# A change to a kernel

A Trainium2 kernel in raw Bass. Each change is traced through the code before it is run; then its result is given, and at the end why.

## The inputs

From the reference program:

~~~python
D_MODEL = 1024
BATCH = 1
SEQ = 512
DEPTH = 2
CHUNK = 64
Q_BLOCK = 128
HEAD_DIM = 64
N_HEADS_DIFF = 4
DIFF_V_DIM = 2 * HEAD_DIM
N_HEADS_SB = 8
N_HEADS_FOX = 8
W_DIFF = N_HEADS_DIFF * DIFF_V_DIM
W_SB = N_HEADS_SB * HEAD_DIM
W_FOX = N_HEADS_FOX * HEAD_DIM
D_MIX = W_DIFF + W_SB + W_FOX
ROT_DIM = HEAD_DIM // 4
ROPE_THETA = 500000.0
NORM_EPS = 1e-6
IN_SPLITS = [W_DIFF, W_DIFF, W_DIFF, W_DIFF,
             W_SB, W_SB, W_SB, W_SB,
             W_FOX, W_FOX, W_FOX, W_FOX,
             N_HEADS_FOX]
D_IN = sum(IN_SPLITS)
GRID_W = 64
CTX_LEN = 256
N_MIXERS = 4
EPS = 1e-6
NEG_INF = -1e30
F32 = jnp.float32
HY_ORDER = 2
HY_SHORT = 3
HY_EMB = 33
HY_FFN = 64
HY_FAST_DECAY = 0.3
HY_SLOW_DECAY = 1.5
HY_TARGET = 1e-2
HY_SHIFT = 0.05
SW_HQ = 16
SW_HKV = 4
SW_REP = SW_HQ // SW_HKV
SW_HD = 64
SW_WINDOW = 128
SW_BLOCK = SW_WINDOW
ROPE_BASE = 10000.0
GD_H = 8
GD_DK = 128
GD_DV = 128
GD_QK = GD_H * GD_DK
GD_V = GD_H * GD_DV
GD_CONV = 3
GD_CHUNK = 64
def setup_inputs(seed=0):
    out = dict(first_inputs(seed))
    for name, value in second_inputs(seed + 1).items():
        if name != "x":
            out[name + "_2"] = value
    return out
def setup_inputs(seed=0):
    import zlib
    import numpy as np
    out = dict(_drawn_inputs(seed))
    spreads = {}
    factors = {'diff_subln': 3.566,
     'ctx_2': 4.753,
     'ada_b_2': 3.944,
     'norm1_w_2': 8.0,
     'norm2_w_2': 39.707,
     'final_norm_w_2': 8.675,
     'hy_b_in_2': 7.938,
     'hy_short_b_2': 7.566,
     'hy_ffn_b1_2': 5.915,
     'hy_ffn_b2_2': 4.331,
     'hy_sin_freq_2': 8.0,
     'hy_b_out_2': 64.0,
     'sw_sink_2': 8.0}
    for name, (base, spread) in spreads.items():
        noise = np.random.default_rng([zlib.crc32(name.encode()), seed]).standard_normal(out[name].shape)
        drawn = base * np.exp(spread * noise) if base else spread * noise
        out[name] = jnp.asarray(drawn.astype(out[name].dtype))
    for name, factor in factors.items():
        out[name] = (out[name] * factor).astype(out[name].dtype)
    return out
~~~

## The kernel

This version passes the check below. Parts that the changes do not touch are left out, as marked.

~~~python
from contextlib import ExitStack
import math
import numpy as np
import concourse.bass as bass
from concourse import mybir
F32 = mybir.dt.float32
BF16 = mybir.dt.bfloat16
ALU = mybir.AluOpType
ACT = mybir.ActivationFunctionType
AX_X = mybir.AxisListType.X
P = 128
D = 1024
KD = D // P
T = 512
TC = 256
DEPTH = 2
# ... lines 17 to 23 left out
WSLOTS = 6
WCH = 2048
LAYER_COLS = {}
GLOBAL_COLS = {}
def _cols(table, spec):
    at = 0
    for name, n in spec:
        table[name] = (at, n)
        at += n
    return at
N_LV = _cols(LAYER_COLS, [("g_pre", KD), ("g_post", KD), ("subln", 1), ("lam_vec", 4), ("f_bias", 1),
                          ("lam_init", 1), ("one_minus", 1), ("ada_b", 48)])
# ... lines 36 to 42 stand in the diff
    i, j = np.arange(P)[:, None], np.arange(P)[None, :]
    m = lambda ok: np.where(ok, 0.0, NEG).astype(np.float32)
    c["masks"] = np.concatenate([m(j // 64 <= i // 64), m(j < i), m(j <= i), m(j >= i)], axis=1)
    inv = np.float32(500000.0) ** (-np.arange(0, 16, 2, dtype=np.float32) / np.float32(16))
    ang = (np.arange(T, dtype=np.float32)[:, None] * inv[None, :]).astype(np.float32)
    cos, sin = np.cos(ang).T, np.sin(ang).T
    rc, rs = np.ones((64, T), np.float32), np.zeros((64, T), np.float32)
# ... lines 50 to 58 left out
    inv = np.float32(10000.0) ** (-np.arange(16, dtype=np.float32) / np.float32(16))
    ang = np.concatenate([row[:, None] * inv, col[:, None] * inv], axis=-1).astype(np.float32)
    cos, sin = np.cos(ang).T, np.sin(ang).T
    perm = np.zeros((64, 64), np.float32)
    for a in range(32):
# ... lines 64 to 84 stand in the diff
        fw_ = (fr * w).astype(np.float32)
# ... lines 86 to 92 stand in the diff
    c["pair"] = pair
    c["iota"] = np.broadcast_to(np.arange(CAP_L, dtype=np.float32), (P, CAP_L)).copy()
    return c
class Map:
    def __init__(self, at=0):
        self.at = at
    def take(self, n):
        a = self.at
        self.at += n
        return a
class Engine:
# ... lines 104 to 106 left out
        self.last = None
        self.phase = 0
        self.loop = None
    def mark(self, sem=None):
        sem = sem or f"{self.name}_step"
        self.counts[sem] = self.counts.get(sem, 0) + 1
        self.last = (self.sems[sem], self.counts[sem])
        return self.sems[sem]
# ... lines 115 to 117 left out
        self.last = None
# ... lines 119 to 122 left out
def end_phase(A):
    if A.last:
        A.e.wait_ge(*A.last)
    A.e.sem_inc(A.sems["arrived"], 1)
    A.e.wait_ge(A.sems["phase_open"], A.opened())
    A.e.sem_inc(A.sems["resumed"], 1)
def open_next_phase(A):
    A.e.wait_ge(A.sems["arrived"], 3)
    first, last = A.sems["_range"]
    A.e.sem_clear(range(first, last + 1))
    A.e.sem_inc(A.sems["phase_open"], 1)
def nth(who, t):
    return sum(1 for x in who[:t + 1] if x == who[t])
PHASE_SEMS = ["arrived", "pe_step", "act_step", "dve_step", "pool_step",
              "const_in", "const2_in", "psum_full", "act_out", "dve_out", "squares", "squares_v", "stat", "rstd", "scaled", "h_ready",
# ... lines 138 to 144 stand in the diff
        S["phase_open"] = ctx.enter_context(nc.semaphore("phase_open"))
        S["resumed"] = ctx.enter_context(nc.semaphore("resumed"))
        for i in range(WSLOTS):
            S[f"w_in{i}"] = ctx.enter_context(nc.semaphore(f"w_in{i}"))
        S["w_used"] = ctx.enter_context(nc.semaphore("w_used"))
# ... lines 150 to 158 left out
        XT_, CT_, HT_, W_ = total.take(KD * T), total.take(KD * TC), total.take(KD * (T + TC)), total.take(WSLOTS * WCH)
        ID_, ON_, GV_, LV_, LS_, MOD_ = (total.take(P), total.take(P), total.take(N_GV), total.take(N_LV),
# ... lines 161 to 167 left out
        ps = ctx.enter_context(nc.psum_tensor("ps", [P, 8, 512], F32))
        def v(at, *dims, p=P, p0=0):
            n = int(np.prod(dims))
            x = M[p0:p0 + p, at:at + n]
            if len(dims) == 2:
                x = x.rearrange("p (a b) -> p a b", b=dims[1])
            if len(dims) == 3:
                x = x.rearrange("p (a b c) -> p a b c", b=dims[1], c=dims[2])
            return x
# ... lines 177 to 182 left out
        IDENT, ONES = v(ID_, P), v(ON_, P)
        MISC = v(MISC_, 96)
# ... lines 185 to 188 left out
        def gv(name, i=0, n=1, p=P):
            at = GV_ + GLOBAL_COLS[name][0] + i
            return M[0:p, at:at + n]
        def lv(name, i=0, n=1, p=P):
            at = LV_ + LAYER_COLS[name][0] + i
            return M[0:p, at:at + n]
        def mod(layer, which, k, side):
            at = MOD_ + layer * 96 + (which * KD + k) * 2 + side
# ... lines 197 to 200 left out
        mm = nc.tensor.matmul
        tr = nc.tensor.transpose
        act = nc.scalar.activation
        tt, ts, stt = nc.vector.tensor_tensor, nc.vector.tensor_scalar, nc.vector.scalar_tensor_tensor
        class Stream:
# ... lines 206 to 219 left out
            def load(self, src):
                s = self.n % WSLOTS
                self.e.wait_ge(S["w_used"], self.number(1))
                self.e.dma_start(v(W_ + s * WCH, WCH), src).then_inc(S[f"w_in{s}"], 16)
                self.n += 1
# ... lines 225 to 241 left out
                self.e.sem_inc(S["w_used"], halves)
                self.n += halves
        N_HYB = 2 * (12 + 12 + 3)
        EB = 8
# ... lines 246 to 310 left out
        SMALL = MISC[:, 32:96]
        HK = [(kind, which, t) for kind in range(3) for which in "qkvg" for t in range(4)]
# ... lines 313 to 466 left out
            mm(ps[:, 7, :], PERM, rope_tile(r), start=True, stop=True).then_inc(A.mark("e_ready"), 1)
# ... lines 468 to 572 left out
                    nc.vector.tensor_copy(QT[:, h, :], ps[:, 6 + hh % 2, :]).then_inc(A.mark("o_out"), 1)
# ... lines 574 to 692 left out
                nc.vector.tensor_copy(YS[:, b, :], ps[:, b, :]).then_inc(A.mark("a_ready"), 1)
# ... lines 694 to 704 left out
        def act_mod_norm(A, n, sq, rs, layer, which, turn, bank=7):
            L, X, H = side(n)
            act_norm(A, X, sq, rs, L, bank, turn)
            for k in range(KD):
                A.e.wait_ge(S["scaled"], (turn - 1) * KD + k + 1)
                act(H[:, k, :], H[:, k, :], ACT.Identity, bias=mod(layer, which, k, n)).then_inc(A.mark("h_ready"), 1)
        def dve_mod_norm(A, n, sq, rs, layer, which, norm, turn):
            L, X, H = side(n)
            sc = v(MOD_ + layer * 96, 48, 2)[:, (which + 1) * KD:(which + 2) * KD, n]
            g = MISC[:, 40:48]
            dve_squares(A, X, sq)
            stt(g, sc, 1.0, gv(norm, layer * KD, KD), ALU.add, ALU.mult).then_inc(A.mark(), 1)
            dve_recip(A, rs, turn)
            for k in range(KD):
# ... lines 719 to 770 stand in the diff
                    A.e.wait_ge(S["dve_out"], j - 1)
                if j == 0:
                    A.e.wait_ge(S["d_ready"], 1)
# ... lines 774 to 787 stand in the diff
                    s = st.get()
                if j >= 4:
                    A.e.wait_ge(S["act_out"], j - 3)
                for k in range(KD):
# ... lines 792 to 795 left out
                    if k == 0 and j % 4 == 0 and j:
                        m.then_inc(S["w_used"], 2)
# ... lines 798 to 821 stand in the diff
                ts(n, n, -MAGIC, None, ALU.add).then_inc(A.mark(), 1)
                A.e.wait_ge(*A.last)
                stt(x, n, -PI2_HI, x, ALU.mult, ALU.add).then_inc(A.mark(), 1)
                A.e.wait_ge(*A.last)
                stt(x, n, -PI2_LO, x, ALU.mult, ALU.add).then_inc(A.mark(), 1)
# ... lines 827 to 832 stand in the diff
                nc.vector.memset(u[:, L + 1:L + 2], 0.0).then_inc(A.mark("d_ready" if u is y.UT[1] else None), 1)
            for j in range(24):
                u, o = y.UT[j % 2], y.U3[:, j, :]
                A.e.wait_ge(S["act_out"], j + 1)
                ts(o, u[:, 1:L + 1], gv("hy_sw", 24 + j), gv("hy_sb", j), ALU.mult, ALU.add).then_inc(A.mark(), 1)
                A.e.wait_ge(*A.last)
# ... lines 839 to 960 stand in the diff
                if b % 4 == 0:
                    s = st.get()
                for k in range(KD):
                    m = mm(ps[:, b, 0:L], Wc[s][:, k, (b % 4) * P:(b % 4 + 1) * P], src[:, k, :],
                           start=(k == 0), stop=(k == KD - 1))
                    if k == 0 and b == 4:
                        m.then_inc(S["w_used"], 2)
                m.then_inc(A.mark("psum_full"), 1)
# ... lines 969 to 972 left out
        def dve_proj_out(A, n, tmp, layer, bias):
            L, X, _ = side(n)
            for b in range(KD):
                A.e.wait_ge(S["psum_full"], b + 1)
                g = mod(layer, 2, b, n)
                if bias:
                    ts(tmp, ps[:, b, 0:L], gv(bias, b), g, ALU.add, ALU.mult).then_inc(A.mark(), 1)
                    A.e.wait_ge(*A.last)
                    tt(X[:, b, :], X[:, b, :], tmp, ALU.add).then_inc(A.mark(), 1)
                    A.e.wait_ge(*A.last)
                else:
                    stt(X[:, b, :], ps[:, b, 0:L], g, X[:, b, :], ALU.mult, ALU.add).then_inc(A.mark(), 1)
            end_phase(A)
# ... lines 986 to 988 left out
        em.at = B_
# ... lines 990 to 1017 left out
        def act_moe_a(A, m_):
# ... lines 1019 to 1026 left out
            for z, n in enumerate(m_.sides):
                L, _, t0 = m_.side(n)[0:3]
                A.e.wait_ge(S["psum_full"], z + 1)
                act(LOGITS[:, t0 * P:t0 * P + L], ps[0:16, 4 + z, 0:L], ACT.Copy).then_inc(A.mark("act_out"), 1)
            for z, n in enumerate(m_.sides):
                L, _, t0 = m_.side(n)[0:3]
# ... lines 1033 to 1039 left out
        def pe_moe_a(A, m_):
            for z, n in enumerate(m_.sides):
                L, _, H = side(n)
                pe_norm(A, SQM(L), L, 7, z + 1)
            A.e.wait_ge(S["const_in"], 32)
            for z, n in enumerate(m_.sides):
                L, _, H = side(n)
# ... lines 1047 to 1051 left out
            for z, n in enumerate(m_.sides):
                L, _, _ = side(n)
# ... lines 1054 to 1218 left out
                nc.vector.tensor_copy(o, i).then_inc(A.mark("dve_out"), 1)
# ... lines 1220 to 1355 left out
                nc.vector.tensor_copy(m_.XS[e % 2], src).then_inc(A.mark("a_ready"), 1)
# ... lines 1357 to 1457 left out
        def pe_sw_a(A, st):
            pe_norm(A, SQW(T), T, 7, 1)
            for j, (w, n, t) in enumerate(SWT):
                L, _, H = side(n)
# ... lines 1462 to 1603 left out
        def dve_sw_c(A):
            def evac_o(gi):
# ... lines 1606 to 1608 left out
                src = ps[h:h + 64, 7, :].rearrange("p (a b q) -> p a b q", a=2, b=2)
# ... lines 1610 to 1649 left out
        def act_final(A):
            act_norm(A, XT, v(AR_, KD, T), v(AR_ + 4096, T), T, 7, 1)
            for k in range(0, KD, 2):
                A.e.wait_ge(S["a_ready"], k + 2)
                A.e.dma_start(out[:, k:k + 2, :], HTL[:, k:k + 2, :]).then_inc(S["stored"], 16)
            A.e.wait_ge(S["stored"], 16 * KD // 2)
        def dve_final(A):
            dve_squares(A, XT, v(AR_, KD, T))
            dve_recip(A, v(AR_ + 4096, T), 1)
# ... lines 1659 to 1665 stand in the diff
        @block.sync
        def _(sp):
# ... lines 1668 to 1676 left out
            with sp.Fori(0, DEPTH) as l:
                st.enter(l, N_HYB)
                wi, wo, wa = (a[n][bass.ds(l, 1)] for n in ("w_in", "w_out", "ada_w_2"))
                for c in range(12):
                    for w in (wi, wa):
                        for half in range(2):
                            st.load(w[:, 2 * c + half].rearrange("o p n -> (o p) n"))
# ... lines 1684 to 1692 stand in the diff
            for c in range(6):
                st.load(a["sw_w_in_2"][c])
# ... lines 1695 to 1698 left out
        def _(e):
            A = Engine(e, "pe", S)
            st = Stream(e)
            e.sem_inc(S["w_used"], WSLOTS)
# ... lines 1703 to 1713 left out
            A.e.wait_ge(S["a_ready"], 2)
# ... lines 1715 to 1722 left out
            A.leave(DEPTH)
            st.leave(DEPTH)
# ... lines 1725 to 1733 stand in the diff
            pe_sw_c(A)
            pe_proj_out(A, st, OS, T)
# ... lines 1736 to 1738 left out
        def _(e):
# ... lines 1740 to 1756 left out
            e.dma_start(CT, a["ctx"]).then_inc(S["const_in"], 16)
            e.wait_ge(S["const_in"], 16)
# ... lines 1759 to 1767 stand in the diff
            act_sw_c(A)
            end_phase(A)
# ... lines 1770 to 1772 left out
        def _(e):
# ... lines 1774 to 1788 left out
                dve_hyb_out(A)
            A.leave(DEPTH)
# ... lines 1791 to 1800 stand in the diff
            dve_proj_out(A, 0, None, 1, None)
            moe(MOES[1])
            dve_final(A)
        @block.gpsimd
        def _(e):
            A = Engine(e, "pool", S)
            open_next_phase(A)
# ... lines 1808 to 1814 stand in the diff
                    open_next_phase(A)
                with e.Fori(0, TURNS) as i:
# ... lines 1817 to 1821 left out
def pack_vectors(inp):
    f = lambda x: np.asarray(x, np.float32)
    col = lambda x: f(x).reshape(-1, P).T
    def short(x):
        x = f(x)
        o = np.zeros((P, x.shape[-1]), np.float32)
        o[:x.shape[0]] = x
        return o
# ... lines 1830 to 1838 left out
        lvs.append(np.concatenate([parts[n] for n in LAYER_COLS], axis=1))
# ... lines 1840 to 1843 left out
    one0 = np.zeros((P, 1), np.float32)
    one0[0] = 1
    dft = lambda L: np.concatenate([np.where(one0 > 0, 1.0, 2.0) / (2 * L), np.full((P, 1), 2.0) / (2 * L)], axis=1)
    g = {
        "c": cc, "pick": pick,
        "norm1": np.concatenate([col(inp["norm1_w_2"][l]) for l in range(2)], axis=1),
        "norm2": np.concatenate([col(inp["norm2_w_2"][l]) for l in range(2)], axis=1),
# ... lines 1851 to 1859 stand in the diff
            np.ascontiguousarray(np.concatenate(lvs, axis=1), dtype=np.float32))
WEIGHTS = ["hy_ffn_w1_2", "hy_ffn_w2_2", "hy_ffn_w3_2", "hy_filter_bias_2", "moe_router_2"]
# ... lines 1862 to 1871 left out
    for at, (x, y, cx, cy) in enumerate(((g, u, 0, 0), (g, u, 1, 1), (d, d, 0, 1))):
        for half in range(2):
# ... lines 1874 to 1877 left out
def prepare(inputs):
    gvec, lvec = pack_vectors(inputs)
    arrays = {n: np.ascontiguousarray(np.asarray(inputs[n])) for n in WEIGHTS}
    f = lambda n: np.asarray(inputs[n], np.float32)
    w_in = f("w_in")
# ... lines 1883 to 1885 left out
    arrays["ada_w_2"] = np.ascontiguousarray(
        f("ada_w_2").reshape(DEPTH, KD, P, 3, WCH).transpose(0, 3, 1, 2, 4).reshape(DEPTH, 3 * KD, P, WCH))
    for n in ("hy_w_in_2", "hy_w_out_2", "sw_w_in_2", "sw_w_out_2"):
# ... lines 1889 to 1894 stand in the diff
    for n, x in shape_constants().items():
        arrays["k_" + n] = np.ascontiguousarray(x)
    return arrays
def kernel(**inputs):
    import concourse.bacc as bacc
    from concourse.bass_utils import run_bass_kernel_spmd
    arrays = prepare(inputs)
# ... lines 1902 to 1908 left out
~~~

## The check

Each version is built for the chip and then run in the instruction-level simulator with its race detector on. The run must end, and the outputs must be finite and agree with the reference within bounds. A version can fail by a data race, a semaphore race, a deadlock, NaN or inf, wrong values, a read of memory that it has not written, or a refusal by the build. The simulator fills memory that was never written with NaN and refuses most reads of bytes that still belong to an earlier tile. The race detector takes semaphore waits and drains, with what follows from them, as order. Queue order serves between TensorE's matmuls and transposes, except in the row-tile case below; on another engine it does not order a compute instruction's write after an earlier compute instruction's read, whatever the distance. It also counts as data races, when nothing orders them, two engines on one PSUM bank and 32-partition quadrant, reads included; two matmuls from different row tiles of one tiling mode into one bank and quadrant; and two Pool instructions in which different Q7 cores both read or both write the same 16 partitions, the cores being counted from each operand's start partition. A wait on an engine's compute instruction covers its earlier compute instructions. Most reads of SBUF or PSUM bytes last written under another tensor's name are refused, padding included.

## Change 1, to the kernel above

~~~diff
--- before.py
+++ after.py
@@ -36,7 +36,7 @@
 N_GV = _cols(GLOBAL_COLS, [("c", 2 * KD), ("pick", 2), ("norm1", 2 * KD), ("norm2", 2 * KD), ("final", KD),
                            ("hy_b_in", 24), ("hy_sw", 72), ("hy_sb", 24), ("hy_b_out", KD),
                            ("ffn_b1", 1), ("ffn_b2", 1), ("freq", 2), ("sink", 16),
-                           ("not0", 1), ("is0", 1), ("dft_l", 2), ("dft_c", 2)])
+                           ("dft_l", 2), ("dft_c", 2)])
 def shape_constants():
     c = {}
     c["ident"] = np.eye(P, dtype=np.float32)
@@ -64,21 +64,19 @@
         perm[a, a + 32] = perm[a + 32, a] = 1
     c["axial"] = np.concatenate([two(np.concatenate([cos, cos])), two(np.concatenate([-sin, sin])), blk(perm)],
                                 axis=1).astype(np.float32)
-    f = np.arange(T)
-    th = 2 * np.pi * ((f[:, None] * f[None, :]) % (2 * T)) / (2 * T)
     tiled = lambda a: a.reshape(-1, P, a.shape[1]).transpose(1, 0, 2).reshape(P, -1)
-    c["dft"] = np.concatenate([tiled(np.cos(th)), tiled(-np.sin(th))], axis=1).astype(np.float32)
     for n, L in (("l", T), ("c", TC)):
-        t = np.arange(L)
-        g = np.arange(P)
-        th = 2 * np.pi * ((t[:, None] * g[None, :]) % (2 * L)) / (2 * L)
-        fw = -np.sin(th)
-        fw[:, 0] = np.where(t % 2, -1.0, 1.0)
-        ny = np.zeros((L, P))
-        ny[:, 0] = 2 * fw[:, 0]
-        c[f"fs0_{n}"] = tiled(fw).astype(np.float32)
-        c[f"gs0_{n}"] = np.ascontiguousarray(fw.T).astype(np.float32)
-        c[f"nyq_{n}"] = tiled(ny).astype(np.float32)
+        half = L // 2
+        even, odd, t, s = 2 * np.arange(half), 2 * np.arange(half) + 1, np.arange(half), np.arange(half + 1)
+        turn = lambda f, x: 2 * np.pi * ((x[:, None] * f[None, :]) % (4 * L)) / (4 * L)
+        fwd = [np.cos(turn(even, 2 * t + 1)), np.cos(turn(odd, 2 * t + 1)),
+               np.sin(turn(even, 2 * t + 1)), np.sin(turn(odd, 2 * t + 1))]
+        fwd[2][:, 0] = np.where(t % 2, -1.0, 1.0)
+        inv = [np.cos(turn(2 * s, even)), np.cos(turn(2 * s, odd)), np.sin(turn(2 * s, even)), np.sin(turn(2 * s, odd))]
+        inv[2][0] = 0.0
+        c[f"fwd_{n}"] = np.concatenate([tiled(x) for x in fwd], axis=1).astype(np.float32)
+        c[f"inv_{n}"] = np.concatenate([tiled(x) for x in inv], axis=1).astype(np.float32)
+        c[f"alt_{n}"] = np.where(s % 2, -1.0, 1.0)[None].astype(np.float32)
         tt = np.linspace(0.0, 1.0, L, dtype=np.float32)[:, None]
         w = (np.float32(2.0 * math.pi) * np.arange(L, dtype=np.float32)[:, None] / np.float32(L)).astype(np.float32)
         fr = np.linspace(1e-4, 15, 16, dtype=np.float32)[None, :]
@@ -86,7 +84,10 @@
         z = np.concatenate([tt, np.cos(fw_), -np.sin(fw_)], axis=-1)
         c[f"pos_{n}"] = np.ascontiguousarray(z.T).astype(np.float32)
         deltas = np.abs(np.linspace(math.log(1e-2) / 1.5, math.log(1e-2) / 0.3, D, dtype=np.float32))
-        c[f"win_{n}"] = (np.exp(-tt * deltas) + np.float32(0.05)).astype(np.float32)
+        win = np.zeros((L + 1, D), np.float32)
+        win[:L] = np.exp(-tt * deltas) + np.float32(0.05)
+        four = np.stack([win[t], win[t + 1], win[L - 1 - t], win[L - t]], axis=1)
+        c[f"win_{n}"] = np.ascontiguousarray(four.reshape(-1, P, 4, 2, 512).transpose(3, 0, 1, 2, 4).reshape(-1, P, WCH))
     pair = np.zeros((P, 2 * CAP_C), np.float32)
     for q in range(4):
         pair[q * CAP_C:(q + 1) * CAP_C, (q // 2) * CAP_C:(q // 2 + 1) * CAP_C] = np.eye(CAP_C)
@@ -138,7 +139,8 @@
               "scores", "maxima", "probs", "weights", "turned", "turned_out", "o_full", "o_out",
               "a_ready", "b_ready", "c_ready", "d_ready", "e_ready", "f_ready", "g_ready",
               "ctx_full", "ctx_out", "ctx_turned", "ctx_silu", "ctx_hidden", "ctx_o_full", "ctx_o_out",
-              "i_ready", "j_ready", "k_ready", "m_ready", "n_ready"]
+              "i_ready", "j_ready", "k_ready", "m_ready", "n_ready",
+              "filter_in", "filter_full", "filter_used", "filter_folded", "data_folded", "product_read", "copied"]
 def build(nc, a, out):
     with ExitStack() as ctx:
         S = {}
@@ -719,52 +721,92 @@
                 stt(H[:, k, :], X[:, k, :], g[:, k:k + 1], rs, ALU.mult, ALU.mult).then_inc(A.mark("scaled"), 1)
             A.e.wait_ge(*A.last)
         ym = Map(AR_)
-        U3_, DC_, DS_ = ym.take(24 * 512), ym.take(2048), ym.take(2048)
-        FS_, GS_, NY_, KS_ = ym.take(512), ym.take(512), ym.take(512), ym.take(4096)
-        WIN_, H2_, T_, W3_, FB_ = ym.take(1024), ym.take(512), ym.take(1024), ym.take(1024), ym.take(512)
+        U3_, FWD_, INV_, ALT_ = ym.take(24 * 512), ym.take(4 * 2 * 256), ym.take(4 * 2 * 257), ym.take(257)
+        KS_, HE_, H2_, HR_ = ym.take(4096), ym.take(4096), ym.take(513), ym.take(513)
+        W3_, FB_ = ym.take(512), ym.take(512)
         assert ym.at <= AR_END, ym.at
-        DC, DS = v(DC_, 4, 512), v(DS_, 4, 512)
         FB = v(FB_, 512, p=1)
-        UT_ = KS_
+        UNITS = [(0, 0), (1, 0), (0, 1), (1, 1)]
+        HEP, HEM, HOM, HOP = 2, 3, 1, 0
+        FILTER_OF = (HEP, HEM, HOM, HOP)
+        DATA_OF = (0, 1, 1, 0)
         class Hy:
             def __init__(s, n):
                 s.n = n
                 s.L = L = (T, TC)[n]
+                s.H = L // 2
                 s.tag = "lc"[n]
-                s.nt = L // P
-                s.step = T // L
+                s.ne = L // P // 2
                 s.U3 = v(U3_, 24, L)
-                s.FS, s.NY = v(FS_, s.nt, P), v(NY_, s.nt, P)
-                s.GS = v(GS_, L)
-                s.UT = [v(UT_ + i * 516, L + 2) for i in range(2)]
-                s.H2 = v(H2_, L, p=64)
-                s.H1 = v(H2_, L, p=64)
-                s.HE, s.HO, s.HB = (v(HT_ + i * 2048, 4, 512) for i in range(3))
+                s.FWD = v(FWD_, 4, s.ne * s.H).rearrange("p a (t f) -> p a t f", f=s.H)
+                s.INV = v(INV_, 4, s.ne * (s.H + 1)).rearrange("p a (f t) -> p a f t", t=s.H + 1)
+                s.ALT = v(ALT_, s.H + 1, p=1)
+                s.HE = v(HE_, 4, s.ne * 512).rearrange("p a (t n) -> p a t n", n=512)
+                s.H2, s.HR = v(H2_, L + 1), v(HR_, L + 1)
+                other = (HT_, HT_ + 2048)[n]
+                s.KS = [v(KS_, 4 * s.ne, 512), v(other, 4 * s.ne, 512)]
+                s.Q_ = (HT_ + KD * T, HT_)[n]
+                s.Q = v(s.Q_, 4, 512)
+                s.FOLD = v(s.Q_, 8, s.H).rearrange("p (a b) t -> p a b t", a=2)
+                s.UT = [v(KS_ + i * 516, L + 2) for i in range(2)]
             def natural(s, c):
-                return v(U3_ + 4 * c * s.L, s.nt, 512)
-            def fwd(s, table, t, f):
-                lo = f * P * s.step
-                return table[:, t, lo:lo + P * s.step:s.step]
-            def inv(s, table, f):
-                return table[:, f, 0:T:s.step]
-        def load_filter_out(e, sem, c, o):
+                return v(U3_ + 4 * c * s.L, 2 * s.ne, 512)
+        HYENAS = [Hy(0), Hy(1)]
+        HY_SLOTS = [12 + 4 * y.ne + 4 for y in HYENAS]
+        def window_slot(e, y, n, j):
+            at = DEPTH * N_HYB + sum(HY_SLOTS[:y.n]) + 12 + n * y.ne + j
+            e.wait_ge(S[f"w_in{at % WSLOTS}"], 16 * (at // WSLOTS + 1))
+            return v(W_ + at % WSLOTS * WCH, 4, 512)
+        def load_filter_out(e, sem, n):
+            c, o = UNITS[n]
             for d in range(2):
                 lo = o * 2048 + d * 1024 + c * 512
-                e.dma_start(v(W3_ + d * 512, 512, p=64), a["hy_ffn_w3_2"][:, lo:lo + 512]).then_inc(sem, 16)
+                e.dma_start(v(W3_, 512, p=64, p0=64 * d), a["hy_ffn_w3_2"][:, lo:lo + 512]).then_inc(sem, 16)
             e.dma_start(FB, a["hy_filter_bias_2"][o:o + 1, c * 512:(c + 1) * 512]).then_inc(sem, 16)
+        def pe_filter(A, y, j, m, bank):
+            r = 64 * (m % 2)
+            lo = j * P
+            h = (y.H2, y.H2, y.HR, y.HR)[m]
+            lo += (0, 1, 1, 0)[m]
+            mm(ps[:, bank, :], h[r:r + 64, lo:lo + P], v(W3_, 512, p=64, p0=r), start=True, stop=True)\
+                .then_inc(A.mark("filter_full"), 1)
+        def dve_filter(A, y, n, j, done, bank, biased=None):
+            w = window_slot(A.e, y, n, j)
+            for m in range(4):
+                A.e.wait_ge(S["filter_full"], done + m + 1)
+                tt(y.HE[:, m, j, :], ps[:, bank + m, :], w[:, m, :], ALU.mult).then_inc(A.mark("filter_used"), 1)
+            if j == 0:
+                A.e.wait_ge(*A.last)
+                tt(y.HE[0:1, 0, 0, :], y.HE[0:1, 0, 0, :], FB, ALU.add).then_inc(A.mark(biased), 1)
+        def dve_filter_fold(A, y, j, half):
+            ra, rb, rc, rd = (y.HE[:, m, j, :] for m in range(4))
+            x0, x1 = y.Q[:, 0, :], y.Q[:, 1, :]
+            A.e.wait_ge(*A.last)
+            if half == 0:
+                tt(x0, ra, rb, ALU.add).then_inc(A.mark(), 1)
+                tt(x1, ra, rb, ALU.subtract).then_inc(A.mark(), 1)
+                A.e.wait_ge(*A.last)
+                tt(ra, rc, rd, ALU.add).then_inc(A.mark(), 1)
+                tt(rb, rc, rd, ALU.subtract).then_inc(A.mark(), 1)
+            else:
+                tt(rc, x0, ra, ALU.add).then_inc(A.mark(), 1)
+                tt(rd, x0, ra, ALU.subtract).then_inc(A.mark(), 1)
+                A.e.wait_ge(*A.last)
+                tt(ra, x1, rb, ALU.add).then_inc(A.mark(), 1)
+                tt(rb, x1, rb, ALU.subtract).then_inc(A.mark("filter_folded"), 1)
         def act_hy_a(A, y):
             e = A.e
             L = y.L
-            pairs = [(v(DC_, 4096), a["k_dft"]), (v(FS_, y.nt * P), a[f"k_fs0_{y.tag}"]),
-                     (v(NY_, y.nt * P), a[f"k_nyq_{y.tag}"]), (v(GS_, L), a[f"k_gs0_{y.tag}"]),
-                     (v(W3_, L, p=33), a[f"k_pos_{y.tag}"]), (v(W3_ + 512, 64, p=33), a["hy_ffn_w1_2"]),
-                     (v(W3_ + 576, 64, p=64), a["hy_ffn_w2_2"])]
+            pairs = [(v(FWD_, 4 * y.ne * y.H), a[f"k_fwd_{y.tag}"]), (v(INV_, 4 * y.ne * (y.H + 1)), a[f"k_inv_{y.tag}"]),
+                     (y.ALT, a[f"k_alt_{y.tag}"]),
+                     (v(HR_, L, p=33), a[f"k_pos_{y.tag}"]), (v(FB_, 64, p=33), a["hy_ffn_w1_2"]),
+                     (v(FB_ + 64, P, p=64), a["hy_ffn_w2_2"])]
             for dst, src in pairs:
                 e.dma_start(dst, src).then_inc(S["const_in"], 16)
-            act_mod_norm(A, y.n, v(KS_, KD, L), v(T_, L), 0, 0, 1)
+            act_mod_norm(A, y.n, v(KS_, KD, L), v(y.Q_, L), 0, 0, 1)
             for r in range(2):
                 A.e.wait_ge(S["b_ready"], r + 1)
-                act(y.H2, v(T_, L, p=64), ACT.Sin).then_inc(A.mark("c_ready"), 1)
+                act(v(H2_, L, p=(64, P)[r]), v(y.Q_, L, p=(64, P)[r]), ACT.Sin).then_inc(A.mark("c_ready"), 1)
             for j in range(24):
                 A.e.wait_ge(S["psum_full"], j + 1)
                 if j >= 2:
@@ -774,14 +816,14 @@
                 act(y.UT[j % 2][:, 1:L + 1], ps[:, j % 4, 0:L], ACT.Identity, bias=gv("hy_b_in", j)).then_inc(A.mark("act_out"), 1)
                 if j == 3:
                     A.e.wait_ge(S["e_ready"], 2)
-                    load_filter_out(e, S["const_in"], 0, 0)
-            A.e.wait_ge(S["const_in"], 16 * 10)
+                    load_filter_out(e, S["const_in"], 0)
+            A.e.wait_ge(S["const_in"], 16 * 9)
             end_phase(A)
         def pe_hy_a(A, y, st):
             L = y.L
             pe_norm(A, v(KS_, KD, L), L, 7, 1)
-            A.e.wait_ge(S["const_in"], 16 * 7)
-            mm(ps[0:64, 6, 0:L], v(W3_ + 512, 64, p=33), v(W3_, L, p=33), start=True, stop=True).then_inc(A.mark("e_ready"), 1)
+            A.e.wait_ge(S["const_in"], 16 * 6)
+            mm(ps[0:64, 6, 0:L], v(FB_, 64, p=33), v(HR_, L, p=33), start=True, stop=True).then_inc(A.mark("e_ready"), 1)
             _, _, H = side(y.n)
             for j in range(24):
                 if j % 4 == 0:
@@ -798,24 +840,35 @@
                 m.then_inc(A.mark("psum_full"), 1)
                 if j == 1:
                     A.e.wait_ge(S["c_ready"], 1)
-                    mm(ps[0:64, 5, 0:L], v(W3_ + 576, 64, p=64), y.H1, start=True, stop=True).then_inc(A.mark("e_ready"), 1)
+                    mm(ps[:, 5, 0:L], v(FB_ + 64, P, p=64), v(H2_, L, p=64), start=True, stop=True).then_inc(A.mark("e_ready"), 1)
+                for t in range(y.ne):
+                    if j == FILTER_AT[t]:
+                        if t == 0:
+                            A.e.wait_ge(S["const_in"], 16 * 9)
+                            A.e.wait_ge(S["i_ready"], 1)
+                        for m in range(4):
+                            if t:
+                                A.e.wait_ge(S["filter_used"], m + 1)
+                            pe_filter(A, y, t, m, 4 + m)
                 if j == 23:
                     st.done(A)
                 elif j % 4 == 3:
                     st.next()
             end_phase(A)
+        FILTER_AT = (17, 19)
         MAGIC = 1.5 * 2.0 ** 23
         PI2_HI = 6.28125
         PI2_LO = TWO_PI - PI2_HI
         PI_IN = 3.1415925
         def dve_hy_a(A, y):
             L = y.L
-            dve_mod_norm(A, y.n, v(KS_, KD, L), v(T_, L), 0, 0, "norm1", 1)
-            x, n = v(T_, L, p=64), v(T_ + 512, L, p=64)
+            dve_mod_norm(A, y.n, v(KS_, KD, L), v(y.Q_, L), 0, 0, "norm1", 1)
             for r in range(2):
                 A.e.wait_ge(S["e_ready"], r + 1)
-                src = ps[0:64, 6 - r, 0:L]
-                ts(x, src, gv("ffn_b1" if r == 0 else "ffn_b2", p=64), gv("freq", r, p=64), ALU.add, ALU.mult).then_inc(A.mark(), 1)
+                rows = (64, P)[r]
+                x, n = v(y.Q_, L, p=rows), v(y.Q_ + 512, L, p=rows)
+                src = ps[0:rows, 6 - r, 0:L]
+                ts(x, src, gv("ffn_b1" if r == 0 else "ffn_b2", p=rows), gv("freq", r, p=rows), ALU.add, ALU.mult).then_inc(A.mark(), 1)
                 A.e.wait_ge(*A.last)
                 ts(n, x, 1 / TWO_PI, MAGIC, ALU.mult, ALU.add).then_inc(A.mark(), 1)
                 A.e.wait_ge(*A.last)
@@ -827,6 +880,9 @@
                 A.e.wait_ge(*A.last)
                 ts(x, x, PI_IN, -PI_IN, ALU.min, ALU.max).then_inc(A.mark("b_ready"), 1)
                 A.e.wait_ge(S["c_ready"], r + 1)
+            nc.vector.memset(y.H2[:, L:L + 1], 0.0).then_inc(A.mark(), 1)
+            A.e.wait_ge(*A.last)
+            nc.vector.tensor_copy(y.HR, y.H2[:, ::-1]).then_inc(A.mark("i_ready"), 1)
             A.e.wait_ge(S["stat"], 1)
             for u in y.UT:
                 nc.vector.memset(u[:, 0:1], 0.0).then_inc(A.mark(), 1)
@@ -839,122 +895,182 @@
                 stt(o, u[:, 0:L], gv("hy_sw", j), o, ALU.mult, ALU.add).then_inc(A.mark(), 1)
                 A.e.wait_ge(*A.last)
                 stt(o, u[:, 2:L + 2], gv("hy_sw", 48 + j), o, ALU.mult, ALU.add).then_inc(A.mark("dve_out"), 1)
-            end_phase(A)
-        def act_hy_b(A, y, c, o):
-            e = A.e
-            for t in range(y.nt):
-                if t >= 2:
-                    A.e.wait_ge(S["dve_out"], t - 1)
-                e.dma_start(v(WIN_ + (t % 2) * 512, 512),
-                            a[f"k_win_{y.tag}"][t * P:(t + 1) * P, c * 512:(c + 1) * 512])\
-                    .then_inc(S[("m_ready", "n_ready")[t % 2]], 16)
-            A.e.wait_ge(S["turned"], y.nt)
-            for t in range(y.nt):
-                act(y.natural(c)[:, t, :], ps[:, t, :], ACT.Copy).then_inc(A.mark("turned_out"), 1)
-            if (c, o) != (1, 1):
-                A.e.wait_ge(S["dve_out"], y.nt)
-                load_filter_out(e, S["i_ready"], c + o, 1 - o)
-            for f in range(2 * y.nt):
-                A.e.wait_ge(S["psum_full"], f + 1)
-                act(v(KS_, 8, 512)[:, f, :], ps[:, f % 4, :], ACT.Copy,
-                           scale=gv("dft_" + y.tag, 0 if f % y.nt == 0 else 1)).then_inc(A.mark("act_out"), 1)
-            if (c, o) != (1, 1):
-                A.e.wait_ge(S["i_ready"], 48)
-            end_phase(A)
-        def pe_hy_b(A, y, c, o):
-            nt = y.nt
-            for t in range(nt):
-                if t >= 2:
-                    A.e.wait_ge(S["dve_out"], t - 1)
-                for d in range(2):
-                    m = mm(ps[:, 4 + 2 * (t % 2) + d, :], y.H2[:, t * P:(t + 1) * P], v(W3_ + d * 512, 512, p=64),
-                           start=True, stop=True)
-                m.then_inc(A.mark("a_ready"), 1)
-                if t == 1:
-                    for tn in range(nt):
-                        for b in range(4):
-                            m = tr(ps[:, tn, b * P:(b + 1) * P], y.U3[:, c * 4 + b, tn * P:(tn + 1) * P], IDENT)
-                        m.then_inc(A.mark("turned"), 1)
-            A.e.wait_ge(S["dve_out"], nt)
-            for g in range(2 * nt):
-                f = g % nt
-                if g == 0:
-                    A.e.wait_ge(S["turned_out"], nt)
-                if g >= 4:
-                    A.e.wait_ge(S["act_out"], g - 3)
-                for t in range(nt):
-                    if g < nt:
-                        m = mm(ps[:, g % 4, :], y.fwd(DC, t, f), y.HE[:, t, :], start=(t == 0), stop=(t == nt - 1))
-                    elif f:
-                        m = mm(ps[:, g % 4, :], y.fwd(DS, t, f), y.HO[:, t, :], start=(t == 0), stop=(t == nt - 1))
+                for t in range(y.ne):
+                    if j == FILTER_AT[t] + 1:
+                        dve_filter(A, y, 0, t, 4 * t, 4)
+                        dve_filter_fold(A, y, t, 0)
+                        dve_filter_fold(A, y, t, 1)
+            end_phase(A)
+        LAST = len(UNITS) - 1
+        def pe_hy_b(A, y, st):
+            ne = y.ne
+            def spectrum(n):
+                A.e.wait_ge(S["filter_folded"], ne * n)
+                A.e.sem_inc(S["w_used"], ne)
+                st.n += ne
+                if n:
+                    A.e.wait_ge(S["turned_out"], 2 * ne * n)
+                for i in range(4 * ne):
+                    kind, g = i // ne, i % ne
+                    if i >= 4:
+                        A.e.wait_ge(S["act_out"], 4 * ne * n + i - 3)
+                    for t in range(ne):
+                        m = mm(ps[:, i % 4, :], y.FWD[:, kind, t, g * P:(g + 1) * P], y.HE[:, FILTER_OF[kind], t, :],
+                               start=(t == 0), stop=(t == ne - 1))
+                    m.then_inc(A.mark("psum_full"), 1)
+            def filters(n):
+                A.e.wait_ge(S["filter_in"], 48 * n)
+                A.e.wait_ge(S["act_out"], 4 * ne * n)
+                for j in range(ne):
+                    for m in range(4):
+                        if j:
+                            A.e.wait_ge(S["filter_used"], 4 * (ne * (n - 1) + j - 1) + m + 1)
+                        pe_filter(A, y, j, m, m)
+            def turn(n):
+                A.e.wait_ge(S["data_folded"], n + 1)
+                if n < LAST:
+                    A.e.wait_ge(S["filter_used"], 4 * ne * (n + 1))
+                else:
+                    A.e.wait_ge(S["act_out"], 4 * ne * (n + 1))
+                for j in range(2 * ne):
+                    for b in range(4):
+                        m = tr(ps[:, j, b * P:(b + 1) * P], y.FOLD[:, j // ne, b, j % ne * P:(j % ne + 1) * P], IDENT)
+                    m.then_inc(A.mark("turned"), 1)
+            def data(n):
+                c, o = UNITS[n]
+                A.e.wait_ge(S["turned_out"], 2 * ne * (n + 1))
+                if n:
+                    A.e.wait_ge(S["o_out"], 4 * n)
+                for i in range(2 * ne):
+                    if i >= 2:
+                        A.e.wait_ge(S["product_read"], 2 * ne * n + i - 1)
+                    for part in range(2):
+                        kind = 2 * part + i // ne
+                        g = i % ne
+                        for t in range(ne):
+                            m = mm(ps[:, 4 + 2 * (i % 2) + part, :], y.FWD[:, kind, t, g * P:(g + 1) * P],
+                                   y.natural(c)[:, DATA_OF[kind] * ne + t, :], start=(t == 0), stop=(t == ne - 1))
+                    m.then_inc(A.mark("c_ready"), 1)
+            def inverse(n):
+                KS = y.KS[n % 2]
+                for b in range(4):
+                    bank = 4 + 2 * (b % 2)
+                    cols = slice(b * P, (b + 1) * P)
+                    sums = [ps[:, bank, 0:y.H + 1], ps[:, bank + 1, 0:y.H + 1]]
+                    if b == 0:
+                        A.e.wait_ge(S["product_read"], 2 * ne * (n + 1) - 1)
+                    if b >= 2:
+                        A.e.wait_ge(S["o_out"], 4 * n + b - 1)
+                    for i in range(2 * ne):
+                        if b == 0:
+                            A.e.wait_ge(S["d_ready"], 2 * ne * n + i + 1)
+                        kind, g = i // ne, i % ne
+                        mm(sums[kind], KS[:, i, cols], y.INV[:, kind, g, :], start=(i == 0), stop=(i == 2 * ne - 1))
+                        m = mm(sums[1 - kind], KS[:, 2 * ne + i, cols], y.INV[:, 2 + kind, g, :],
+                               start=(i == 0), stop=(i == 2 * ne - 1))
+                        if i == 0:
+                            mm(sums[0], KS[0:1, 2 * ne, cols], y.ALT, start=False, stop=False)
+                    m.then_inc(A.mark("o_full"), 1)
+            for n in range(-1, LAST + 1):
+                if n >= 0:
+                    data(n)
+                if n < LAST:
+                    spectrum(n + 1)
+                if n + 2 <= LAST:
+                    filters(n + 2)
+                if n < LAST:
+                    turn(n + 1)
+                if n >= 0:
+                    inverse(n)
+            end_phase(A)
+        def act_hy_b(A, y):
+            ne = y.ne
+            load_filter_out(A.e, S["filter_in"], 1)
+            for n in range(-1, LAST + 1):
+                if n < LAST:
+                    KS = y.KS[(n + 1) % 2]
+                    if n >= 1:
+                        A.e.wait_ge(S["o_full"], 4 * n)
+                    for i in range(4 * ne):
+                        A.e.wait_ge(S["psum_full"], 4 * ne * (n + 1) + i + 1)
+                        act(KS[:, i, :], ps[:, i % 4, :], ACT.Copy,
+                            scale=gv("dft_" + y.tag, 0 if i in (0, 2 * ne) else 1)).then_inc(A.mark("act_out"), 1)
+                    if n + 3 <= LAST:
+                        A.e.wait_ge(S["filter_full"], 4 * ne * (n + 2))
+                        A.e.wait_ge(S["b_ready"], n + 2)
+                        load_filter_out(A.e, S["filter_in"], n + 3)
+                    c = UNITS[n + 1][0]
+                    for j in range(2 * ne):
+                        A.e.wait_ge(S["turned"], 2 * ne * (n + 1) + j + 1)
+                        act(y.natural(c)[:, j, :], ps[:, j, :], ACT.Copy).then_inc(A.mark("turned_out"), 1)
+                if n >= 0:
+                    for b in range(4):
+                        A.e.wait_ge(S["o_full"], 4 * n + b + 1)
+                        if b >= 2:
+                            A.e.wait_ge(S["o_out"], 4 * n + b - 1)
+                        act(y.Q[:, 2 + b % 2, 0:y.H + 1], ps[:, 5 + 2 * (b % 2), 0:y.H + 1], ACT.Copy)\
+                            .then_inc(A.mark("copied"), 1)
+            end_phase(A)
+        def dve_hy_b(A, y):
+            ne, L, H = y.ne, y.L, y.H
+            def products(n):
+                KS = y.KS[n % 2]
+                q = [y.Q[:, i, :] for i in range(4)]
+                A.e.wait_ge(S["act_out"], 4 * ne * (n + 1))
+                for i in range(2 * ne):
+                    A.e.wait_ge(S["c_ready"], 2 * ne * n + i + 1)
+                    bank = 4 + 2 * (i % 2)
+                    ur, ui = ps[:, bank, :], ps[:, bank + 1, :]
+                    kr, ki = KS[:, i, :], KS[:, 2 * ne + i, :]
+                    tt(q[0], ur, kr, ALU.mult).then_inc(A.mark(), 1)
+                    tt(q[1], ui, ki, ALU.mult).then_inc(A.mark(), 1)
+                    tt(q[2], ur, ki, ALU.mult).then_inc(A.mark(), 1)
+                    tt(q[3], ui, kr, ALU.mult).then_inc(A.mark("product_read"), 1)
+                    A.e.wait_ge(*A.last)
+                    tt(kr, q[0], q[1], ALU.subtract).then_inc(A.mark(), 1)
+                    if i == 0:
+                        tt(ki, q[2], q[3], ALU.add).then_inc(A.mark(), 1)
+                        A.e.wait_ge(*A.last)
+                        nc.vector.tensor_copy(kr[0:1], q[0][0:1]).then_inc(A.mark(), 1)
+                        ts(ki[0:1], q[1][0:1], -1.0, None, ALU.mult).then_inc(A.mark("d_ready"), 1)
                     else:
-                        mm(ps[:, g % 4, :], y.FS[:, t, :], y.HO[:, t, :], start=(t == 0), stop=False)
-                        m = mm(ps[:, g % 4, :], y.NY[:, t, :], y.HB[:, t, :], start=False, stop=(t == nt - 1))
-                m.then_inc(A.mark("psum_full"), 1)
-            A.e.wait_ge(S["act_out"], 2 * nt)
-            for f in range(nt):
-                if f >= 2:
-                    A.e.wait_ge(S["b_ready"], f - 1)
-                for part in range(2):
-                    for t in range(nt):
-                        w = y.fwd(DC, t, f) if part == 0 else y.fwd(DS, t, f) if f else y.FS[:, t, :]
-                        m = mm(ps[:, 2 * (f % 2) + part, :], w, y.natural(c)[:, t, :], start=(t == 0), stop=(t == nt - 1))
-                m.then_inc(A.mark("c_ready"), 1)
-            A.e.wait_ge(S["d_ready"], nt)
-            for b in range(4):
-                for f in range(2 * nt):
-                    rhs = y.inv(DC, f) if f < nt else y.GS if f == nt else y.inv(DS, f - nt)
-                    m = mm(ps[:, 4 + b, 0:y.L], v(KS_, 8, 512)[:, f, b * P:(b + 1) * P], rhs,
-                           start=(f == 0), stop=(f == 2 * nt - 1))
-                m.then_inc(A.mark("o_full"), 1)
-            end_phase(A)
-        def dve_hy_b(A, y, c, o):
-            nt = y.nt
-            KS = v(KS_, 8, 512)
-            t0, t1 = v(T_, 512), v(T_ + 512, 512)
-            for t in range(nt):
-                w = v(WIN_ + (t % 2) * 512, 512)
-                A.e.wait_ge(S["a_ready"], t + 1)
-                A.e.wait_ge(S[("m_ready", "n_ready")[t % 2]], 16 * (t // 2 + 1))
-                fw, bw = ps[:, 4 + 2 * (t % 2), :], ps[:, 5 + 2 * (t % 2), :]
-                hb = y.HB[:, t, :]
-                tt(t0, fw, w, ALU.mult).then_inc(A.mark(), 1)
-                if t == 0:
-                    stt(hb, bw, gv("not0"), w, ALU.mult, ALU.mult).then_inc(A.mark(), 1)
+                        tt(ki, q[2], q[3], ALU.add).then_inc(A.mark("d_ready"), 1)
                     A.e.wait_ge(*A.last)
-                    tt(t0[0:1], t0[0:1], FB, ALU.add).then_inc(A.mark(), 1)
-                else:
-                    tt(hb, bw, w, ALU.mult).then_inc(A.mark(), 1)
-                A.e.wait_ge(*A.last)
-                tt(y.HE[:, t, :], t0, hb, ALU.add).then_inc(A.mark(), 1)
-                tt(y.HO[:, t, :], t0, hb, ALU.subtract).then_inc(A.mark("dve_out"), 1)
-                A.e.wait_ge(*A.last)
-            krp, kip = y.HO[:, 0, :], y.HO[:, 1, :]
-            A.e.wait_ge(S["act_out"], nt + 1)
-            A.e.wait_ge(S["psum_full"], 2 * nt)
-            ts(kip, KS[:, nt, :], gv("not0"), None, ALU.mult).then_inc(A.mark(), 1)
-            ts(krp, KS[:, 0, :], gv("not0"), None, ALU.mult).then_inc(A.mark(), 1)
-            A.e.wait_ge(*A.last)
-            stt(krp, KS[:, nt, :], gv("is0"), krp, ALU.mult, ALU.add).then_inc(A.mark(), 1)
-            A.e.wait_ge(*A.last)
-            q = [t0, t1, v(WIN_, 512), v(WIN_ + 512, 512)]
-            A.e.wait_ge(S["act_out"], 2 * nt)
-            for f in range(nt):
-                A.e.wait_ge(S["c_ready"], f + 1)
-                ur, ui = ps[:, 2 * (f % 2), :], ps[:, 2 * (f % 2) + 1, :]
-                kr, ki = KS[:, f, :], KS[:, nt + f, :]
-                kr_i, ki_ = (krp, kip) if f == 0 else (kr, ki)
-                tt(q[0], ur, kr, ALU.mult).then_inc(A.mark(), 1)
-                tt(q[1], ui, ki_, ALU.mult).then_inc(A.mark(), 1)
-                tt(q[2], ur, ki_, ALU.mult).then_inc(A.mark(), 1)
-                tt(q[3], ui, kr_i, ALU.mult).then_inc(A.mark("b_ready"), 1)
-                A.e.wait_ge(*A.last)
-                tt(kr, q[0], q[1], ALU.subtract).then_inc(A.mark(), 1)
-                tt(ki, q[2], q[3], ALU.add).then_inc(A.mark("d_ready"), 1)
-                A.e.wait_ge(*A.last)
-            for b in range(4):
-                A.e.wait_ge(S["o_full"], b + 1)
-                tt(y.U3[:, c * 4 + b, :], ps[:, 4 + b, 0:y.L], y.U3[:, 8 * (o + 1) + c * 4 + b, :], ALU.mult).then_inc(A.mark(), 1)
+            def fold(n):
+                c = UNITS[n][0]
+                for b in range(4):
+                    u = y.U3[:, 4 * c + b, :]
+                    tt(y.FOLD[:, 0, b, :], u[:, 0:H], u[:, H:L][:, ::-1], ALU.add).then_inc(A.mark(), 1)
+                    tt(y.FOLD[:, 1, b, :], u[:, 0:H], u[:, H:L][:, ::-1], ALU.subtract)\
+                        .then_inc(A.mark("data_folded" if b == 3 else None), 1)
+            def filters(n):
+                A.e.wait_ge(S["psum_full"], 4 * ne * n)
+                for j in range(ne):
+                    dve_filter(A, y, n, j, 4 * (ne * (n - 1) + j), 0, "b_ready")
+            def gate(n, b):
+                c, o = UNITS[n]
+                z = y.U3[:, 4 * c + b, :]
+                pa, pb = ps[:, 4 + 2 * (b % 2), 0:H + 1], y.Q[:, 2 + b % 2, 0:H + 1]
+                A.e.wait_ge(S["copied"], 4 * n + b + 1)
+                tt(z[:, 0:H], pa[:, 1:H + 1], pb[:, 1:H + 1], ALU.add).then_inc(A.mark(), 1)
+                tt(z[:, H:L][:, ::-1], pa[:, 0:H], pb[:, 0:H], ALU.subtract).then_inc(A.mark("o_out"), 1)
+                A.e.wait_ge(*A.last)
+                tt(z, z, y.U3[:, 8 * (o + 1) + 4 * c + b, :], ALU.mult).then_inc(A.mark(), 1)
+            for n in range(-1, LAST + 1):
+                if n >= 0:
+                    products(n)
+                if n < LAST:
+                    fold(n + 1)
+                if n + 2 <= LAST:
+                    filters(n + 2)
+                if n < 0:
+                    A.e.wait_ge(S["turned"], 2 * ne)
+                for b in range(4):
+                    if n >= 0:
+                        gate(n, b)
+                    if n + 2 <= LAST and b < 2 * ne:
+                        dve_filter_fold(A, y, b // 2, b % 2)
+                A.e.wait_ge(*A.last)
             end_phase(A)
         def pe_proj_out(A, st, src, L):
             for b in range(KD):
@@ -1659,7 +1775,6 @@
             for k in range(KD):
                 stt(HTL[:, k, :], XT[:, k, :], gv("final", k), v(AR_ + 4096, T), ALU.mult, ALU.mult)\
                     .then_inc(A.mark("a_ready"), 1)
-        HYENAS = [Hy(0), Hy(1)]
         MOES = [Moe(0), Moe(1)]
         H_PHASES = 3
         TURNS = N_EXP // EB
@@ -1684,9 +1799,12 @@
                 for c in range(6):
                     st.load(wo[:, c].rearrange("o p n -> (o p) n"))
             st.leave(DEPTH)
-            for _y in HYENAS:
+            for y in HYENAS:
                 for c in range(12):
                     st.load(a["hy_w_in_2"][c])
+                for c, _o in UNITS:
+                    for j in range(y.ne):
+                        st.load(a[f"k_win_{y.tag}"][c * y.ne + j])
                 for c in range(4):
                     st.load(a["hy_w_out_2"][c])
             experts(0)
@@ -1725,9 +1843,7 @@
             end_phase(A)
             for y in HYENAS:
                 pe_hy_a(A, y, st)
-                for c in range(2):
-                    for o in range(2):
-                        pe_hy_b(A, y, c, o)
+                pe_hy_b(A, y, st)
                 pe_proj_out(A, st, y.U3, y.L)
             moe(MOES[0])
             pe_sw_a(A, st)
@@ -1759,9 +1875,7 @@
             end_phase(A)
             for y in HYENAS:
                 act_hy_a(A, y)
-                for c in range(2):
-                    for o in range(2):
-                        act_hy_b(A, y, c, o)
+                act_hy_b(A, y)
                 end_phase(A)
             moe(MOES[0])
             act_sw_a(A)
@@ -1791,10 +1905,8 @@
             end_phase(A)
             for y in HYENAS:
                 dve_hy_a(A, y)
-                for c in range(2):
-                    for o in range(2):
-                        dve_hy_b(A, y, c, o)
-                dve_proj_out(A, y.n, v(T_, y.L), 0, "hy_b_out")
+                dve_hy_b(A, y)
+                dve_proj_out(A, y.n, v(y.Q_, y.L), 0, "hy_b_out")
             moe(MOES[0])
             dve_sw_a(A)
             dve_sw_c(A)
@@ -1808,7 +1920,7 @@
             with e.Fori(0, DEPTH) as l:
                 for _p in range(H_PHASES):
                     open_next_phase(A)
-            for _p in range(1 + 2 * (1 + 4 + 1)):
+            for _p in range(1 + 2 * 3):
                 open_next_phase(A)
             for layer in range(2):
                 for _p in range(3):
@@ -1851,9 +1963,9 @@
         "final": col(inp["final_norm_w_2"]), "hy_b_in": col(inp["hy_b_in_2"]),
         "hy_sw": np.concatenate([col(inp["hy_short_w_2"][i]) for i in range(3)], axis=1),
         "hy_sb": col(inp["hy_short_b_2"]), "hy_b_out": col(inp["hy_b_out_2"]),
-        "ffn_b1": short(f(inp["hy_ffn_b1_2"])[:, None]), "ffn_b2": short(f(inp["hy_ffn_b2_2"])[:, None]),
-        "freq": short(f(inp["hy_sin_freq_2"]).T), "sink": np.broadcast_to(f(inp["sw_sink_2"])[None], (P, 16)),
-        "not0": 1 - one0, "is0": one0, "dft_l": dft(T), "dft_c": dft(TC),
+        "ffn_b1": short(f(inp["hy_ffn_b1_2"])[:, None]), "ffn_b2": short(np.tile(f(inp["hy_ffn_b2_2"]), 2)[:, None]),
+        "freq": short(np.tile(f(inp["hy_sin_freq_2"]).T, (2, 1))), "sink": np.broadcast_to(f(inp["sw_sink_2"])[None], (P, 16)),
+        "dft_l": dft(T), "dft_c": dft(TC),
     }
     gvec = np.concatenate([g[n] for n in GLOBAL_COLS], axis=1)
     return (np.ascontiguousarray(gvec, dtype=np.float32),
@@ -1889,6 +2001,7 @@
         arrays[n] = column_slots(f(n))
     arrays["moe_w"] = np.stack([expert_slots(f("moe_w_gate_2")[l], f("moe_w_up_2")[l], f("moe_w_down_2")[l])
                                 for l in range(DEPTH)])
+    arrays["hy_ffn_w2_2"] = np.tile(f("hy_ffn_w2_2"), (1, 2))
     arrays["x"] = transposed(inputs["x"][0])
     arrays["ctx"] = transposed(inputs["ctx_2"][0])
     arrays["k_gvec"], arrays["k_lvec"] = gvec, lvec
~~~

### Trace

1. The diff, in order.
- `GLOBAL_COLS` and `pack_vectors` lose `not0` and `is0`. `ffn_b2` and `freq` become 128 rows.
- `shape_constants` drops `dft`, `fs0`, `gs0` and `nyq`, adds `fwd`, `inv` and `alt`, and recasts `win` as slots of 2048.
- Seven names join `PHASE_SEMS`.
- The `ym` map is re-cut. `Hy` gains `FWD`, `INV`, `ALT`, `HR`, two `KS`, `Q` and `FOLD`.
- New helpers: `window_slot`, `pe_filter` (four banks), `dve_filter`, `dve_filter_fold`.
- The `hy_a` trio loads six constants, doubles the second FFN layer to 128 rows, and makes unit 0's filter in banks 4-7.
- The `hy_b` trio becomes one phase over four units.
- The sync stream adds window loads, the pool count becomes `1 + 2 * 3`, and `hy_ffn_w2_2` is tiled.

2. Removed names: does anything printed still use `not0` or `is0`? Their readers were in the old `dve_hy_b`, which is deleted. `one0` is still used by `dft`. Both the column table and `g` lose the two names, so the concatenation order agrees.

3. Constant shapes. For L=512, half=256 and ne=2. `tiled(fwd)` is [128, 2*256], four of them 2048, equal to `FWD_`. `inv` is [256, 257], tiled 514, four 2056, equal to `INV_`. `alt` is [1, 257]. `four` is [256,4,1024], giving four slots of [128,2048], indexed by `c * y.ne + j`. All agree.

4. Algebra, with angle θ = π(t+1/2)f/L. Replacing t by L-1-t multiplies cos by (-1)^f and sin by -(-1)^f, so even cosines take sums and odd cosines differences, and sines the opposite: `DATA_OF = (0, 1, 1, 0)` fits. `pe_filter` gives f[t], b[t+1], f[L-1-t] and b[L-t], matching the four windows. The fold leaves HOP in 0, HOM in 1, HEP in 2 and HEM in 3, matching `FILTER_OF`. The values look right.

5. Space: the old map is 26112 words and the new one 26891, that is 3116 bytes more. `AR_END` is in omitted lines, so `assert ym.at <= AR_END` cannot be totalled.

6. Overlays. For n=0, `KS[1]` covers HT_ to HT_+4096 and `Q` the next 2048. For n=1, `Q` is HT_ to HT_+2048 and `KS[1]` the next 2048, while H presumably lies above. In `hy_a` the rstd area `Q_` later holds the sine argument x, and n sits at `Q_ + 512`. Each round closes with `A.e.wait_ge(S["c_ready"], r + 1)`.

7. FB reuse: `FB_` holds w1 and w2 until `load_filter_out(e, S["const_in"], 0)`. That load stands behind `e_ready` 2, after both FFN matmuls. `const_in` totals 6+3=9 DMAs, and the wait for 6 is met before the last three start. No mixed count arises.

8. Could the window slots deadlock? `at` starts at 108 + 12. Load index 13 needs 8 slots released beyond the initial 6; at j=16 the fourth `m.then_inc(S["w_used"], 2)` gives 8. PE's filters at j=17 and j=19 therefore find windows 12 and 13. At j=19 PE waits for `filter_used`, which DVE gives in its j=18 trip after `act_out` 19, needing `psum_full` 19, already produced, and `dve_out` 17 from DVE's own j=16 trip. Later units need 10, 12 and 14 released, and `spectrum(0)` brings the total to 14. No cycle here.

9. PSUM in `hy_a`: projection uses banks 0-3 and the filter 4-7. `i_ready` comes after DVE has read banks 6 and 5. m=0 and m=1 use different row tiles but also different banks, since the bank is `4 + m` on both trips. On the second trip `filter_used` precedes each write.

10. Now `dve_filter_fold`, first run in `dve_hy_a` at j=18, t=0, instruction by instruction on VectorE. Half 0 begins with `A.e.wait_ge(*A.last)`. Then x0 and x1 are written from ra and rb; a wait follows; then ra and rb are overwritten from rc and rd. The wait covers the reads of ra and rb, so half 0 is ordered.

11. Half 1 begins with a wait. `tt(rc, x0, ra, ALU.add)` and `tt(rd, x0, ra, ALU.subtract)` only read x0 and ra, and rc and rd were last read in half 0, before the wait. A second wait follows, covering the reads of ra. Then come two lines with nothing between them:
`tt(ra, x1, rb, ALU.add).then_inc(A.mark(), 1)`
`tt(rb, x1, rb, ALU.subtract).then_inc(A.mark("filter_folded"), 1)`
The first reads rb, which is `y.HE[:, 1, j, :]`, 512 words on 128 partitions. The second writes those same bytes. Does anything order that write after the first one's read? The first increments `dve_step`, but no wait on it stands before the second.

12. Does the engine's own order serve? By the check, queue order on an engine other than TensorE does not order a write after an earlier read, at any distance; only a wait or drain does. The Trainium skill's VectorE page describes the DRAIN after each op as a start-to-start gap and says it is no data-visibility fence. The second instruction's in-place read of rb is within itself and is not the issue; the earlier instruction's read is. The suspicion stands: write after read on `HE` row 1, unordered on every schedule.

13. The neighbouring code separates such pairs. In `products`, the four reads of kr and ki precede `A.e.wait_ge(*A.last)` before kr is rewritten. In `gate`, a wait precedes `tt(z, z, ...)`. Nothing similar stands between the two fold lines.

14. Remaining places, briefly. `filters` in `hy_b` waits for `psum_full` 4*ne*n, after which `HE` is no longer read by the previous spectrum. `load_filter_out(n + 3)` waits for `filter_full` and `b_ready` n+2. `gate` takes one PSUM operand, the other being copied by ScalarE to `Q`. Phase counts are three per side on each engine, matching `1 + 2 * 3`.

15. Weighing. The algebra, slot counts and phases hold. The unseen `AR_END` is a small build risk. The unordered pair in half 1 is met in the first fold of the first Hyena and repeats in every fold, independent of timing. The forecast is that the race detector reports a data race on rb.

Verdict before the run: it fails with a data race (chance of passing: 5 in 100).

### Result

The version passed the check. It also gave the right result on a Trainium2 chip.

## Why change 1 passed

A near version failed with a data race:

~~~text
PsumBankConflict: PSUM bank conflict (core 0): DVE READ(ps) and the earlier PE WRITE(ps) both use PSUM bank 4, partitions 0-31, and nothing orders them: the earlier instruction is PE instruction #2780 and engine DVE is only synchronized with PE instructions through #2772.
Prior Instruction I-4421 :  PE Matmult wait:S[d_ready]>=14 out=[dt.float32@ps_set+2048:[[4096, 128], [1, 257]]] in=[dt.float32@mem_set+40459:[[53150, 128], [1, 257]], dt.float32@mem_set+6656:[[53150, 128], [1, 128]]] start_tensor_calc=False stop_tensor_calc=False tile_size=(128, 128) tile_position=(0, 0) 
[cut]
~~~

From that version to this one:

~~~diff
--- before.py
+++ after.py
@@ -958,4 +958,6 @@
                     cols = slice(b * P, (b + 1) * P)
                     sums = [ps[:, bank, 0:y.H + 1], ps[:, bank + 1, 0:y.H + 1]]
+                    if b == 0:
+                        A.e.wait_ge(S["product_read"], 2 * ne * (n + 1) - 1)
                     if b >= 2:
                         A.e.wait_ge(S["o_out"], 4 * n + b - 1)
~~~

The riskiest place is `inverse`. Its outputs use banks 4-7, the banks `data` has just filled for `products`. At b == 0 it writes banks 4 and 5.

With ne = 2, products i = 0 and i = 2 read banks 4 and 5, while i = 1 and i = 3 read 6 and 7. The `d_ready` wait at trip i covers products through i only, so in the near version the first matmuls of the last unit could start before product 2 was read. In the earlier units `turn` stands between `data` and `inverse` and waits for `data_folded`, which DVE marks after `products`.

The message shows this. `wait:S[d_ready]>=14` is 4·3+1+1, so n = 3, i = 1; the output starts at word 2048, bank 4, 257 columns. DVE is synchronized only through #2772, likely the matmul marking `c_ready` 15. Then come four matmuls of data i = 3, three of inverse i = 0, and #2780. The DVE read is likely `ur` of product 2. On that order its input could also be overwritten.

The added line waits for `product_read` 2·2·4−1 = 15, whose increment is on the last read of product 2. For ne = 1 it waits for product 0. Banks 6 and 7, first written at b = 1, follow the `d_ready` waits of b = 0 through i = 3. The deciding rule, two engines on one bank and quadrant unordered, is in the check, the PSUM page and the message.

The trace in hindsight. Steps 12 and 15 went wrong; what step 11 reads from the code is true. The pair `tt(ra, x1, rb, ALU.add)` and `tt(rb, x1, rb, ALU.subtract)` stands in the passing version, yet no race was reported, so "unordered on every schedule" was no certain failure. The check's sentence on queue order reads as the trace took it. Why the detector accepts this pair the printed text does not show; possibly the second instruction's own read of rb replaces the earlier one. For the chip, step 12 used the VectorE page's caveat, which concerns a read after a write; that page also says the next op does not start until the pipe empties, with an exception for ops not held. The chip run was right.

No step visited `inverse`; step 14 passed over it. Listing readers of banks 4 and 5 would have shown product 2 against `A.e.wait_ge(S["product_read"], 2 * ne * (n + 1) - 1)`.

Step 8 says PE's filters find the windows; it is `dve_filter`, through `window_slot`, that waits for and reads them. Step 13 counts `gate` among such pairs, but the wait there separates writes of z from a later read of z, not a write after a read.

To carry over. When a matmul loop reuses PSUM banks that another engine still reads, find the last reader of each bank and check that a wait before the first write covers it, not merely the wait for that trip's operand.
